# A change to a kernel

A Trainium2 kernel in Tile. Each change is traced through the code before it is run; then its result is given, and at the end why.

## The inputs

From the reference program:

~~~python
D_MODEL = 1024
BATCH = 1
SEQ = 256
DEPTH = 2
MIX_W = D_MODEL // 4
N_BRANCH = 4
CHUNK = 64
EPS = 1e-6
ROPE_BASE = 10000.0
CONV_K = 4
RET_HEADS = 4
RET_DK = MIX_W // RET_HEADS
RET_DV = MIX_W // RET_HEADS
SSD_HEADS = 4
SSD_P = MIX_W // SSD_HEADS
SSD_N = 128
SSD_GROUPS = 2
SSD_CONV_CH = MIX_W + 2 * SSD_GROUPS * SSD_N
GLA_HEADS = 4
GLA_DK = MIX_W // (2 * GLA_HEADS)
GLA_DV = MIX_W // GLA_HEADS
GLA_RANK = 16
GLA_TAU = 16.0
ML_HEADS = 4
ML_DK = MIX_W // ML_HEADS
ML_DV = MIX_W // ML_HEADS
D_FF = 2816
N_EXPERTS = 8
TOP_K = 2
EXPERT_FF = 2816
IN_SIZES = (
    MIX_W, MIX_W, MIX_W, MIX_W,
    MIX_W, SSD_CONV_CH, SSD_HEADS,
    GLA_HEADS * GLA_DK, GLA_HEADS * GLA_DK, MIX_W, MIX_W, GLA_RANK,
    2 * MIX_W, MIX_W, MIX_W, ML_HEADS, ML_HEADS,
    N_BRANCH * D_MODEL,
)
IN_COLS = sum(IN_SIZES)
Q_BLOCK = 128
NEG_INF = -1e30
MLA_HEADS = 8
QK_NOPE = 64
QK_ROPE = 32
V_HEAD = 64
Q_LORA = 256
KV_LORA = 128
ROPE_THETA = 10000.0
POOL_GROUPS = 4
def setup_inputs(seed=0):
    out = dict(first_inputs(seed))
    for name, value in second_inputs(seed + 1).items():
        if name != "x":
            out[name + "_2"] = value
    return out
def setup_inputs(seed=0):
    import zlib
    import numpy as np
    out = dict(_drawn_inputs(seed))
    spreads = {}
    factors = {'ret_norm_g': 4.864,
     'gla_norm_g': 2.789,
     'ml_conv_b': 3.07,
     'ml_b_i': 64.0,
     'ml_norm_g': 8.0,
     'g_cq_2': 5.71,
     'g_ckv_2': 3.471}
    for name, (base, spread) in spreads.items():
        noise = np.random.default_rng([zlib.crc32(name.encode()), seed]).standard_normal(out[name].shape)
        drawn = base * np.exp(spread * noise) if base else spread * noise
        out[name] = jnp.asarray(drawn.astype(out[name].dtype))
    for name, factor in factors.items():
        out[name] = (out[name] * factor).astype(out[name].dtype)
    return out
~~~

## The kernel

This version passes the check below. Parts that the changes do not touch are left out, as marked.

~~~python
from contextlib import ExitStack, contextmanager
import numpy as np
import concourse.bass as bass
import concourse.tile as tile
from concourse import mybir
F32 = mybir.dt.float32
F32R = mybir.dt.float32r
I32 = mybir.dt.int32
AF = mybir.ActivationFunctionType
ALU = mybir.AluOpType
AX = mybir.AxisListType
PSUM = bass.MemoryType.PSUM
D = 1024
S = 256
KD = D // 128
FF = 2816
NE = 8
EPS = 1e-6
NEG = -1e30
KH = 2
K2 = KH // 2
def const_tables():
# ... lines 23 to 33 left out
    ang = (t.astype(np.float32)[None, :] * np.tile(inv.astype(np.float32), 4)[:, None]).astype(np.float32)
# ... lines 35 to 59 left out
CBASE = ["U", "L", "ones", "before", "iota1"]
CONE = ["caus", "mneg", "qcos", "qsin", "kcos", "ksin", "gsub", "gblk", "hmask", "bmask"]
CTWO = ["mcos", "msin", "rcnt"]
def pack(parts):
    off, cols, n = {}, [], 0
    for name, a in parts:
        a = np.asarray(a)
        if a.shape[0] < 128:
            a = np.concatenate([a, np.zeros((128 - a.shape[0], a.shape[1]), a.dtype)], 0)
        off[name] = (n, a.shape[1])
        n += a.shape[1]
        cols.append(a)
    return np.ascontiguousarray(np.concatenate(cols, 1)), off
def fm(v):
    return np.ascontiguousarray(v.reshape(-1, 128).T)
def bc(v):
    return np.broadcast_to(v.reshape(1, -1), (128, v.size))
GAINS = [("mix_norm_g", 0), ("mix_norm_g", 1), ("ffn_norm_g", 0), ("ffn_norm_g", 1), ("final_norm_g", None),
# ... lines 78 to 100 left out
class Net:
    def __init__(self, ctx, tc, A, offs, stop=None):
        self.tc, self.nc, self.A, self.offs, self.stop = tc, tc.nc, A, offs, stop
        nc = tc.nc
        self.const = ctx.enter_context(tc.tile_pool(name="const", bufs=1))
        self.wp = ctx.enter_context(tc.tile_pool(name="wp", bufs=1))
        self.act = ctx.enter_context(tc.tile_pool(name="act", bufs=1))
        self.ps = ctx.enter_context(tc.tile_pool(name="ps", bufs=4, space=PSUM))
        lead = self.const.tile([128, A["lead"].shape[1]], F32, name="lead")
        self.x = [self.const.tile([128, D], F32, name=f"x{t}") for t in range(2)]
        self.xss = self.new_ss()
        self.cb = self.const.tile([128, A["cbase"].shape[1]], F32, name="cbase")
# ... lines 113 to 125 left out
        self.cone = self.const.tile([128, 1], F32, name="cone1")
        nc.vector.memset(self.cone, 1.0)
    def mm(self, name="mm"):
        return self.ps.tile([128, 512], F32, tag="mm", name=name)
    def sm(self, name="sm"):
        return self.ps.tile([128, 512], F32, tag="sm", name=name)
    def wload(self, src, width=512):
        nc = self.nc
        srcs = src if isinstance(src, list) else [src]
        k = srcs[0].shape[0] // 128
        n = sum(a.shape[1] for a in srcs)
        out = []
        with self.prio(WPRIO):
            raw = self.wp.tile([128, RAWCOLS], F32, tag="raw", name="raw", bufs=RAWBUFS)
            rv = raw[:, :k * n].rearrange("p (k c) -> p k c", k=k)
            c = 0
            for a in srcs:
                nc.sync.dma_start(rv[:, :, c:c + a.shape[1]], a.rearrange("(k p) c -> p k c", p=128))
                c += a.shape[1]
            for kk in range(k):
                row = []
                for c in range(0, n, width):
                    m = min(width, n - c)
                    hi = self.wp.tile([128, 512], F32R, tag="whi", name="whi", bufs=SPBUFS)
                    lo = self.wp.tile([128, 512], F32R, tag="wlo", name="wlo", bufs=SPBUFS)
                    self.split(hi[:, :m], lo[:, :m], rv[:, kk, c:c + m])
                    row.append((hi, lo))
                out.append(row)
        return out
    @contextmanager
    def prio(self, p):
        old = self.tc.cur_priority
        self.tc.cur_priority = p
        yield
        self.tc.cur_priority = old
    def mm3(self, out, a, b, start, stop):
        mm = self.nc.tensor.matmul
        mm(out, a[0], b[0], start=start, stop=False)
        mm(out, a[1], b[0], start=False, stop=False)
        mm(out, a[0], b[1], start=False, stop=stop)
    def split(self, hi, lo, src, scale=None):
        nc = self.nc
        if scale is None:
            nc.scalar.copy(hi, src)
            nc.vector.tensor_tensor(lo, src, hi.bitcast(F32), ALU.subtract)
        else:
            nc.scalar.activation(hi, src, AF.Copy, scale=scale)
            nc.vector.scalar_tensor_tensor(lo, src, scale, hi.bitcast(F32), ALU.mult, ALU.subtract)
    def rstd(self, ss, inv_n, pool, tag, mul=1.0):
        nc = self.nc
        n = ss.shape[-1]
        v, y, u, z = [pool.tile([128, n], F32, tag="rs" + tag + a, name="rs" + a, bufs=2) for a in "vyuz"]
# ... lines 178 to 190 left out
    def gain(self, src):
        g = self.T([128, D], "gain")
        with self.prio(CPRIO):
            self.nc.sync.dma_start(g, src.partition_broadcast(128))
        return g
    def sumsq(self, src, ss, junk):
        self.nc.scalar.activation(junk[:, :src.shape[-1]], src, AF.Square, accum_out=ss)
    def sq_half(self, src, ss, c, scale=1.0):
        junk = self.act.tile([128, 512], F32, tag="junk", name="junk", bufs=2)
        self.nc.scalar.activation(junk, src, AF.Square, scale=scale, accum_out=ss[:, c:c + 1])
    def new_ss(self):
        return [self.act.tile([128, 2], F32, tag=f"xss{t}", name="xss", bufs=2) for t in range(2)]
    def rstd_of(self, ss):
        s = self.act.tile([128, 1], F32, tag="nss", name="nss", bufs=2)
        self.tt(s, ss[:, 0:1], ss[:, 1:2], ALU.add)
        return self.rstd(s, 1.0 / D, self.act, "n")
    def norm_begin(self, g):
        self.ng = g
        self.nhT = [self.act.tile([128, KD, S], F32R, tag=f"hT{i}", name=f"hT{i}") for i in range(2)]
    def norm_tile(self, t):
        nc, hT, g = self.nc, self.nhT, self.ng
        ts = slice(t * 128, (t + 1) * 128)
        for q in range(0, KD, 4):
            p = self.sm("pT")
            for k in range(4):
                nc.tensor.transpose(p[:, k * 128:(k + 1) * 128], self.x[t][:, (q + k) * 128:(q + k + 1) * 128],
                                    self.ident)
            for k in range(4):
                self.split(hT[0][:, q + k, ts], hT[1][:, q + k, ts], p[:, k * 128:(k + 1) * 128],
                           g[:, q + k:q + k + 1])
    def norm_scale(self, rs=None, feat=True):
        nc = self.nc
        rr = self.act.tile([128, 4], F32, tag="rr", name="rr", bufs=2)
        if rs is None:
            s = self.act.tile([128, 2], F32, tag="nss2", name="nss2", bufs=2)
# ... lines 226 to 230 left out
        if feat:
            rb = self.act.tile([128, S], F32, tag="rb", name="rb", bufs=2)
            dg = self.act.tile([128, S], F32, tag="dg", name="dg")
# ... lines 234 to 242 left out
    def keep_t(self, out, p, t):
        self.nc.scalar.activation(out, p, AF.Copy, scale=self.r[t])
    def keep_f(self, out, p):
        n = p.shape[-1] // S
        rb = self.rb[:p.shape[0]]
        if n == 1:
            self.tt(out, p, rb, ALU.mult)
        else:
            self.tt(out.rearrange("p (a s) -> p a s", a=n), p.rearrange("p (a s) -> p a s", a=n),
                    rb.unsqueeze(1).to_broadcast([p.shape[0], n, S]), ALU.mult)
    def to_T(self, hT, h, t, n, scale=None):
        nc = self.nc
        for q in range(0, n, 4):
            m = min(4, n - q)
            p = self.sm("pT")
            for k in range(m):
                nc.tensor.transpose(p[:, k * 128:(k + 1) * 128], h[:, (q + k) * 128:(q + k + 1) * 128], self.ident)
            pv = p[:, :m * 128].rearrange("p (k i) -> p k i", k=m)
            self.split(hT[0][:, q:q + m, t * 128:(t + 1) * 128], hT[1][:, q:q + m, t * 128:(t + 1) * 128], pv,
                       scale)
    def tok(self, hT, k, t):
        return (hT[0][:, k, t * 128:(t + 1) * 128], hT[1][:, k, t * 128:(t + 1) * 128])
    def gemm(self, hT, src, parts, by_tile=False):
        nc = self.nc
        nK = src.shape[0] // 128
        outs = []
        for p in parts:
            if p[0] == "t":
                outs.append([self.mm(), self.mm()])
            else:
                outs.append(None)
        nf = sum(p[0] == "f" for p in parts)
        fb = self.fb = [self.mm() for _ in range((nf + 1) // 2)]
        j = 0
        for i, p in enumerate(parts):
            if p[0] == "f":
                outs[i] = fb[j // 2][:, (j % 2) * S:(j % 2 + 1) * S]
                j += 1
        if by_tile:
            ws = [self.wload(src[k0 * 128:(k0 + KH) * 128, :]) for k0 in range(0, nK, KH)]
            for t in range(2):
                for k in range(nK):
                    hi, lo = ws[k // KH][k % KH][0]
                    for p, o in zip(parts, outs):
                        cs = slice(p[1], p[1] + p[2])
                        self.mm3(o[t][:, :p[2]], self.tok(hT, k, t), (hi[:, cs], lo[:, cs]), k == 0, k == nK - 1)
            return outs
        for k0 in range(0, nK, KH):
            nk = min(KH, nK - k0)
            w = self.wload(src[k0 * 128:(k0 + nk) * 128, :])
            self.gemm_half(hT, w, k0, nk, nK, parts, outs)
        return outs
    def gemm_half(self, hT, w, k0, nk, nK, parts, outs):
        for kk in range(nk):
            k = k0 + kk
            hi, lo = w[kk][0]
            st, sp = k == 0, k == nK - 1
            jf = 0
            for p, o in zip(parts, outs):
                if p[0] == "t":
                    c0, n = p[1], p[2]
                    for t in range(2):
                        self.mm3(o[t][:, :n], self.tok(hT, k, t),
                                 (hi[:, c0:c0 + n], lo[:, c0:c0 + n]), st, sp)
                else:
                    self.mmf(o, p[1](hi), p[1](lo), hT, k, st and jf % 2 == 0, sp)
                    jf += 1
    def T(self, shape, tag, dt=F32, bufs=1):
        return self.mx.tile(shape, dt, tag=tag, name=tag, bufs=bufs)
    def slot(self, shape, name):
        return self.view(self.mx.tile([128, 512], F32, tag="slot", name=name, bufs=NSLOT), shape)
    def eslot(self, shape, name):
        return self.view(self.mx.tile([128, 512], F32, tag="eslot", name=name, bufs=NESLOT), shape)
    @staticmethod
    def view(t, shape):
        n = int(np.prod(shape[1:]))
        v = t[:shape[0], :n]
        if len(shape) == 3:
            return v.rearrange("p (a b) -> p a b", a=shape[1])
        if len(shape) == 4:
            return v.rearrange("p (a b c) -> p a b c", a=shape[1], b=shape[2])
        return v
    def P(self, name):
        o, w = self.offs[self.pp_name][name + str(self.layer)]
        return self.pp[:, o:o + w]
    def half(self, name):
        o, w = self.offs[self.pp_name][name + str(self.layer)]
        o -= self.offs[self.pp_name]["ssd_conv_b" + str(self.layer)][0]
        return self.convh[:, o:o + w]
    def tt(self, out, a, b, op):
        self.nc.vector.tensor_tensor(out, a, b, op)
    def silu2(self, out, src):
        self.nc.scalar.activation(out, src, AF.Tanh, scale=0.5)
        self.nc.vector.scalar_tensor_tensor(out, out, 1.0, src, ALU.add, ALU.mult)
    def log_sig_parts(self, z, tag, scale=1.0):
        nc = self.nc
        shp = list(z.shape)
        m0, e, ln = [self.T(shp, tag + n) for n in "mel"]
        nc.vector.tensor_scalar(m0, z, 0.0, scale, ALU.min, ALU.mult)
        nc.scalar.activation(e, z, AF.Abs)
        nc.scalar.activation(e, e, AF.Exp, scale=-1.0)
        nc.scalar.activation(ln, e, AF.Ln, bias=self.cone[:, 0:1])
        return m0, e, ln
    def conv_silu(self, src, w, b, taps, out):
        nc = self.nc
        acc = self.T([128, S], "cva", bufs=2)
        sg = self.T([128, S], "cvs", bufs=2)
        nc.scalar.activation(acc, src, AF.Identity, bias=b, scale=w[:, taps - 1:taps])
        for s in range(1, taps):
            nc.vector.scalar_tensor_tensor(acc[:, s:], src[:, :S - s], w[:, taps - 1 - s:taps - s],
                                           acc[:, s:], ALU.mult, ALU.add)
        nc.scalar.activation(sg, acc, AF.Tanh)
        nc.vector.scalar_tensor_tensor(out, sg, 1.0, acc, ALU.add, ALU.mult)
    def head_out(self, o, gate, g, tag, add=0.0):
        nc = self.nc
        sq = self.slot([128, 8, 64], "hsq")
        ss = self.T([128, 8], "hss", bufs=2)
        y = self.slot([128, 8, 64], "hy")
        o8 = o.rearrange("p (a d) -> p a d", d=64)
        nc.scalar.activation(sq, o8, AF.Square)
        nc.vector.tensor_reduce(ss, sq, AX.X, ALU.add)
        r = self.rstd(ss, 1.0 / 64, self.mx, "h", 0.5)
        self.tt(y, o8, r.unsqueeze(2).to_broadcast([128, 8, 64]), ALU.mult)
        yf = y.rearrange("p a d -> p (a d)")
        nc.vector.scalar_tensor_tensor(yf, gate, add, yf, ALU.add, ALU.mult)
        return self.br_T(y.rearrange("p (t a) d -> p t (a d)", t=2), g, 2, tag)
    def br_T(self, y, g, n, tag):
        nc = self.nc
        hl = [self.T([128, n, S], f"{tag}{i}", F32R) for i in range(2)]
        for q in range(0, n, 2):
            p = self.sm("pT")
            for k in range(2):
                for t in range(2):
                    nc.tensor.transpose(p[:, k * S + t * 128:k * S + t * 128 + 128],
                                        y[:, t, (q + k) * 128:(q + k + 1) * 128], self.ident)
            if g is None:
                pv = p.rearrange("p (k s) -> p k s", k=2)
                self.split(hl[0][:, q:q + 2, :], hl[1][:, q:q + 2, :], pv)
            else:
                for k in range(2):
                    self.split(hl[0][:, q + k, :], hl[1][:, q + k, :], p[:, k * S:(k + 1) * S],
                               g[:, q + k:q + k + 1])
        return hl
    def retention(self, qk, vg):
        nc, K = self.nc, self.K
# ... lines 388 to 447 left out
    def ssd(self, szp, xb, bcp, dt):
# ... lines 449 to 463 left out
        R = [self.slot([128, 4, 128], "sR") for _ in range(2)]
# ... lines 465 to 487 left out
        for blk in range(3):
# ... lines 489 to 494 left out
            G = self.slot([128, 2, 2, 128], "sG")
# ... lines 496 to 513 left out
        for t in range(2):
            self.sumsq(y[:, t], ss[:, t:t + 1], sm_[t])
        r = self.rstd(ss, 1.0 / 1024, self.mx, "s", 0.5)
        for t in range(2):
            nc.vector.tensor_scalar(y[:, t], y[:, t], r[:, t:t + 1], None, ALU.mult)
        return self.br_T(y, self.P("ssd_norm_g"), 2, "ys")
    def gla(self, qp, kp, vg, gap):
        nc, K, C = self.nc, self.K, self.C
# ... lines 522 to 533 left out
        m0, _, ln = self.log_sig_parts(p[:, :S], "gl", 1.0 / 16)
# ... lines 535 to 583 left out
        A = []
# ... lines 585 to 612 left out
    def mlstm(self, qkp, vo, lf, ip):
# ... lines 614 to 623 left out
        R = [self.slot([128, 4, 128], "mR") for _ in range(2)]
# ... lines 625 to 633 left out
        m = self.T([128, 2, 4], "mm_")
        mx = self.T([128, 3, 4], "mmx")
        nc.vector.tensor_copy(m.rearrange("p t h -> p (t h)"), pc[:, :8])
        mneg = K["mneg"].unsqueeze(1).to_broadcast([128, 4, 128])
        dms = []
        for blk in range(3):
# ... lines 640 to 645 left out
            else:
                nc.tensor.matmul(p, C["U"], R[blk // 2], start=True, stop=True)
                self.tt(dm, p.rearrange("p (h j) -> p h j", h=4), mneg, ALU.add)
            nc.vector.tensor_reduce(mx[:, blk], dm, AX.X, ALU.max)
            self.tt(m[:, (blk + 1) // 2], m[:, (blk + 1) // 2], mx[:, blk], ALU.max)
            dms.append(dm)
        nm = self.T([128, 2, 4], "mnm")
# ... lines 653 to 658 left out
        for t in range(2):
            nj = 128 * (t + 1)
            for par in range(2):
                p = self.sm()
                r0 = slice(64 * par, 64 * par + 64)
                for hh in range(2):
                    nc.tensor.matmul(p[:, hh * nj:hh * nj + nj], us[0][r0, hh, t * 128:t * 128 + 128], us[1][r0, hh, :nj],
                                     start=True, stop=True)
                pv = p[:, :2 * nj].rearrange("p (h j) -> p h j", h=2)
# ... lines 668 to 678 left out
        nc.scalar.activation(em, nm, AF.Exp)
        nc.vector.scalar_tensor_tensor(den, den, -1.0, den, ALU.mult, ALU.max)
        self.tt(den, den, em, ALU.max)
        nc.vector.reciprocal(den, den)
        sT = []
# ... lines 684 to 694 left out
        for h in range(4):
# ... lines 696 to 698 left out
            nc.tensor.matmul(o[:, os_], sT[2][:, h], v[1][:, hs], start=False, stop=True)
        hh = self.slot([128, 8, 64], "mh")
        self.tt(hh, o.rearrange("p (a d) -> p a d", d=64),
                den.rearrange("p t h -> p (t h)").unsqueeze(2).to_broadcast([128, 8, 64]), ALU.mult)
        return self.head_out(hh.rearrange("p a d -> p (a d)"), gate.rearrange("p t c -> p (t c)"),
                             self.P("ml_norm_g"), "ym", 1.0)
    def gates(self, wg):
        sig = []
        for c in range(2):
            o = self.gemm(self.hT, wg[:, c * 512:(c + 1) * 512], [("t", 0, 512)])[0]
            for t in range(2):
                g = self.T([128, 512], "gate", bufs=NGATE)
                self.nc.scalar.activation(g, o[t], AF.Tanh, scale=self.rh[t])
                sig.append(g)
        return sig
    def merge(self, sig, y, wbr, nk, merged, first, last):
        nc = self.nc
        ws = [self.wload(wbr[k0 * 128:(k0 + K2) * 128, :]) for k0 in range(0, nk, K2)]
        for t in range(2):
            for c in range(2):
                p = self.mm()
                for k in range(nk):
                    self.mm3(p, self.tok(y, k, t), ws[k // K2][k % K2][c], k == 0, k == nk - 1)
                g = sig[c * 2 + t]
                mt = merged[t][:, c * 512:(c + 1) * 512]
                if first:
                    nc.vector.scalar_tensor_tensor(mt, g, 1.0, p, ALU.add, ALU.mult)
                else:
                    nc.vector.scalar_tensor_tensor(g, g, 1.0, p, ALU.add, ALU.mult)
                    (nc.vector if last else nc.gpsimd).tensor_tensor(mt, mt, g, ALU.add)
# ... lines 729 to 732 left out
        def one(k, t, wt, cs=(0, 1)):
            for c in cs:
                self.mm3(ps[t][c], lhs(k, t), wt[0][c], k == 0, k == nK - 1)
        def row(k):
            return self.wload(w[k * 128:(k + 1) * 128, :])
# ... lines 738 to 752 left out
        def last(t, c):
            for k in range(tail, nK):
                one(k, t, ws[k - tail], (c,))
# ... lines 756 to 772 left out
    def adder(self, r=None):
        self.xss = self.new_ss()
        def done(t, c, p):
            xs = self.x[t][:, c * 512:(c + 1) * 512]
            if r is None:
                self.tt(xs, p, xs, ALU.add)
            else:
                self.nc.vector.scalar_tensor_tensor(xs, p, r[t], xs, ALU.mult, ALU.add)
            self.sq_half(xs, self.xss[t], c)
        return done
    def merged_out(self, merged, w, done, nxt, late):
        nc = self.nc
        mT = {}
        for t in range(2):
            for q in range(2):
                p = self.sm("pT")
                for k in range(4):
                    kk = q * 4 + k
                    nc.tensor.transpose(p[:, k * 128:(k + 1) * 128], merged[t][:, kk * 128:(kk + 1) * 128],
                                        self.ident)
                mT[t, q] = [self.eslot([128, 512], "mT").bitcast(F32R) for _ in range(2)]
                self.split(mT[t, q][0], mT[t, q][1], p, 0.5)
        ps = [[self.mm() for c in range(2)] for t in range(2)]
        def lhs(k, t):
            ks = slice(k % 4 * 128, k % 4 * 128 + 128)
            return mT[t, k // 4][0][:, ks], mT[t, k // 4][1][:, ks]
        self.accumulate(ps, lhs, w, done, nxt, late, HEAD)
    def mix1(self, l, nxt):
        nc, A = self.nc, self.A
        self.layer = l
        hT = self.hT
        W = A["w_in"][l]
        def blk(c0):
            return lambda w: w[:, c0:c0 + 128]
        self.load_consts(self.mx, CONE, "cone")
        self.convh = self.T([128, 50], "convh")
        o = self.offs["pone"][f"ssd_conv_b{l}"][0]
        nc.vector.tensor_scalar(self.convh, self.pp[:, o:o + 50], 0.5, None, ALU.mult)
        merged = [self.act.tile([128, D], F32, tag="h", name=f"mg{t}", bufs=2) for t in range(2)]
        y, sig = {}, {}
        def gates(n):
            sig[n] = self.gates(W[:, 3868 + n * 1024:3868 + (n + 1) * 1024])
        def merge(n, first=False):
            self.merge(sig[n], y[n], A["w_branch"][l, n], 2, merged, first, n == 0)
        gvg = self.gemm(hT, W[:, 2332:2844], [("t", 0, 512)], True)[0]
        gvgs = [self.eslot([128, 512], "gvgs") for _ in range(2)]
# ... lines 819 to 827 left out
        nc.scalar.copy(s12, p[:, :56].rearrange("p (t c) -> p t c", t=2))
        gq = self.T([128, S], "gq")
        gk = self.T([128, S], "gk")
        nc.vector.scalar_tensor_tensor(gq, o[1], 32.0 ** -0.5, self.rb, ALU.mult, ALU.mult)
        self.keep_f(gk, o[2])
        dt, lf, ip = self.small_logs([s12[:, t, 16:20] for t in range(2)], [s12[:, t, 20:28] for t in range(2)])
        y[2] = self.gla(gq, gk, gvgs, ga)
        self.gemm(hT, W[:, 2844:3356], [("f", blk(c)) for c in (0, 128, 256, 384)])
        mq = [self.eslot([128, 2, S], "mqr") for _ in range(2)]
        for i in range(2):
            self.keep_f(mq[i].rearrange("p a s -> p (a s)"), self.fb[i])
        ovo = self.gemm(hT, W[:, 3356:3868], [("t", 0, 512)])[0]
        vo = [self.eslot([128, 512], "mvo") for _ in range(2)]
        for t in range(2):
            self.keep_t(vo[t], ovo[t], t)
        y[3] = self.mlstm([mq[i // 2][:, i % 2] for i in range(4)], vo, lf, ip)
        gates(2)
        o = self.gemm(hT, W[:, 1024:1536], [("t", 0, 256), ("f", blk(256)), ("f", blk(384))])
# ... lines 846 to 869 left out
    def ffn(self, w1, w3, w2, done_of, nxt, late):
# ... lines 871 to 873 left out
        G = [self.T([128, FF // 128, S], f"G{i}", F32R) for i in range(2)]
# ... lines 875 to 887 left out
        for c0 in range(256, FF, 512):
            ps = [[self.mm(), self.sm()] for m in range(2)]
            for k0 in range(0, KD, KH):
                for m, w in enumerate((w1, w3)):
                    wt = self.wload(w[k0 * 128:(k0 + KH) * 128, c0:c0 + 512])
                    for kk in range(KH):
                        k = k0 + kk
                        hi, lo = wt[kk][0]
                        for b in range(4):
                            bs = slice(b * 128, b * 128 + 128)
# ... lines 898 to 906 left out
        py = [[self.mm() for c in range(2)] for t in range(2)]
        self.accumulate(py, lambda k, t: self.tok(G, k, t), w2, done_of(self.r), nxt, late)
    def mmf(self, o, wh, wl, hT, k, start, stop):
        mm = self.nc.tensor.matmul
        xh, xl = hT[0][:, k, :], hT[1][:, k, :]
        mm(o, wh, xh, start=start, stop=False, skip_group_check=True)
        mm(o, wl, xh, start=False, stop=False, skip_group_check=True)
        mm(o, wh, xl, start=False, stop=stop, skip_group_check=True)
    def ffn1(self, l, nxt):
        A = self.A
        self.ffn(A["ffn_w1"][0], A["ffn_w3"][0], A["ffn_w2"][0], self.adder, nxt, False)
    def swiglu(self, hT, w1, w3, w2, done):
        nc = self.nc
        G = [self.T([128, FF // 128, 128], f"G{i}", F32R, bufs=2) for i in range(2)]
        for c0 in range(0, FF, 512):
            n = min(512, FF - c0)
            ps = [self.mm() for m in range(2)]
            for k0 in range(0, KD, KH):
                for m, w in enumerate((w1, w3)):
                    wt = self.wload(w[k0 * 128:(k0 + KH) * 128, c0:c0 + n])
                    for kk in range(KH):
                        k = k0 + kk
                        hi, lo = wt[kk][0]
                        self.mm3(ps[m][:, :n], (hT[0][:, k], hT[1][:, k]), (hi[:, :n], lo[:, :n]),
                                 k == 0, k == KD - 1)
# ... lines 932 to 940 left out
        py = [[self.mm() for c in range(2)]]
        self.accumulate(py, lambda k, t: (G[0][:, k, :], G[1][:, k, :]), w2, done)
    def route(self, hT):
# ... lines 944 to 969 left out
        nc.vector.tensor_scalar(sel, sel, 1.5, None, ALU.is_lt)
        mx = self.T([128, 2], "lmx")
        nc.vector.tensor_reduce(mx, lg, AX.X, ALU.max)
        gate = self.T([128, 2, 8], "egate")
        self.tt(gate, lg, mx.unsqueeze(2).to_broadcast([128, 2, 8]), ALU.subtract)
        nc.scalar.activation(gate, gate, AF.Exp)
        self.tt(gate, gate, sel, ALU.mult)
        nc.vector.tensor_reduce(mx, gate, AX.X, ALU.add)
        nc.vector.reciprocal(mx, mx)
        self.tt(gate, gate, mx.unsqueeze(2).to_broadcast([128, 2, 8]), ALU.mult)
        p = self.sm()
        nc.tensor.matmul(p[:, 0:8], C["U"], sel[:, 0], start=True, stop=True)
# ... lines 982 to 987 left out
        cnt = self.T([128, 1], "cnt")
        nc.vector.tensor_reduce(cnt, p[:, 16:24], AX.X, ALU.max)
        ci = self.T([128, 1], "cnti", I32)
        nc.vector.tensor_copy(ci, cnt)
        return sel, gate, pos, ci
    def expert(self, e, base, hs, sel, gate, pos):
        nc, A = self.nc, self.A
        P = self.T([128, 2, 128], "oh", F32R, bufs=2)
        ps = pos
        if base:
            ps = self.T([128, 2, 8], "posb", bufs=2)
            nc.vector.tensor_scalar(ps, pos, -float(base), None, ALU.add)
        for t in range(2):
            nc.vector.tensor_scalar(P[:, t], self.C["iota1"], ps[:, t, e:e + 1], sel[:, t, e:e + 1],
                                    ALU.is_equal, ALU.mult)
        pP = self.sm("pT")
        for t in range(2):
            nc.tensor.transpose(pP[:, t * 128:t * 128 + 128], P[:, t].bitcast(F32), self.ident)
        PT = self.T([128, S], "ohT", F32R, bufs=2)
        nc.scalar.copy(PT, pP[:, :S])
        xg = self.T([128, D], "xg")
        for c in range(2):
            p = self.sm()
            cs = slice(c * 512, (c + 1) * 512)
            for t in range(2):
                for i in range(2):
                    nc.tensor.matmul(p, P[:, t], hs[t][i][:, cs], start=t + i == 0, stop=t + i == 2)
            nc.scalar.copy(xg[:, cs], p)
        gT = [self.T([128, KD, 128], f"xgT{i}", F32R) for i in range(2)]
        self.to_T(gT, xg, 0, KD)
        def done(_, c, py):
            yh = self.T([128, 512], "yeh", F32R)
            yl = self.T([128, 512], "yel", F32R)
            self.split(yh, yl, py)
            for t in range(2):
                p = self.sm()
                nc.tensor.matmul(p, PT[:, t * 128:t * 128 + 128], yh, start=True, stop=False)
                nc.tensor.matmul(p, PT[:, t * 128:t * 128 + 128], yl, start=False, stop=True)
                xs = self.x[t][:, c * 512:(c + 1) * 512]
                nc.vector.scalar_tensor_tensor(xs, p, gate[:, t, e:e + 1], xs, ALU.mult, ALU.add)
        self.swiglu(gT, A["moe_w1"][0, e], A["moe_w3"][0, e], A["moe_w2"][0, e], done)
    def moe(self, l):
# ... lines 1030 to 1033 left out
        for t in range(2):
            f = self.act.tile([128, D], F32, tag="h", name="h", bufs=2)
            h.append([self.T([128, D], f"hs{i}", F32R, bufs=2) for i in range(2)])
            nc.vector.scalar_tensor_tensor(f, self.x[t], self.r[t], g, ALU.mult, ALU.mult)
            self.split(h[t][0], h[t][1], f)
        for e in range(NE):
            self.expert(e, 0, h, sel, gate, pos)
        if OVERFLOW:
            with tc.If(nc.values_load(ci[0:1, 0:1], min_val=0, max_val=S) > CAP):
                for e in range(NE):
                    self.expert(e, 128, h, sel, gate, pos)
    def mla(self, cin, l):
        nc, A = self.nc, self.A
        K = self.K
        wq = [self.wload(A["w_uq"][l, k * 128:(k + 1) * 128, :], 384)[0] for k in range(2)]
        wkv = self.wload(A["w_ukv"][l])[0]
        cq = self.slot([128, 2, 256], "cq")
        ckv = self.slot([128, 2, 128], "ckv")
        ss = self.T([128, 4], "css")
        for t in range(2):
            self.sumsq(cin[t][:, :256], ss[:, t:t + 1], cq[:, t])
            self.sumsq(cin[t][:, 256:384], ss[:, 2 + t:3 + t], ckv[:, t])
        nc.vector.tensor_scalar(ss[:, 2:4], ss[:, 2:4], 2.0, None, ALU.mult)
        r = self.rstd(ss, 1.0 / 256, self.mx, "c")
        for t in range(2):
            nc.vector.tensor_scalar(cq[:, t], cin[t][:, :256], r[:, t:t + 1], None, ALU.mult)
            nc.vector.tensor_scalar(ckv[:, t], cin[t][:, 256:384], r[:, 2 + t:3 + t], None, ALU.mult)
        gq, gk = self.P("g_cq"), self.P("g_ckv")
        cqT = self.br_T(cq, gq, 2, "ycT")
        ckT = [self.T([128, S], f"ckT{i}", F32R) for i in range(2)]
        p = self.sm("pT")
        for t in range(2):
            nc.tensor.transpose(p[:, t * 128:t * 128 + 128], ckv[:, t], self.ident)
        self.split(ckT[0], ckT[1], p[:, :S], gk[:, 0:1])
        cos = K["mcos"].rearrange("p (t d) -> p t d", t=2)
        sin = K["msin"].rearrange("p (t d) -> p t d", t=2)
        def rope(dst, src, t, n):
            shp = [128, n, 16]
            c = cos[:, t].unsqueeze(1).to_broadcast(shp)
            s = sin[:, t].unsqueeze(1).to_broadcast(shp)
            w = self.T([128, 4, 4, 16], "rp", bufs=2)
            self.tt(w[:, 0, :n], src[:, :, 0:16], c, ALU.mult)
            self.tt(w[:, 1, :n], src[:, :, 16:32], s, ALU.mult)
            self.tt(w[:, 2, :n], src[:, :, 16:32], c, ALU.mult)
            self.tt(w[:, 3, :n], src[:, :, 0:16], s, ALU.mult)
            self.tt(dst[:, :, 0:16], w[:, 0, :n], w[:, 1, :n], ALU.subtract)
            self.tt(dst[:, :, 16:32], w[:, 2, :n], w[:, 3, :n], ALU.add)
        qT, kT, v = {}, {}, [self.slot([128, 8, 64], "mlv") for _ in range(2)]
        for t in range(2):
            kr = self.T([128, 1, 32], "krr", bufs=2)
            rope(kr, cin[t][:, 384:416].unsqueeze(1), t, 1)
            for hh in range(2):
                q = self.slot([128, 4, 96], "mq")
                kk = self.slot([128, 4, 96], "mk")
                p = self.sm()
                for k in range(2):
                    hi, lo = wq[k][hh]
                    self.mm3(p[:, :384], self.tok(cqT, k, t), (hi[:, :384], lo[:, :384]), k == 0, k == 1)
                nc.scalar.copy(q, p[:, :384].rearrange("p (h d) -> p h d", d=96))
                p = self.sm()
                tk = slice(t * 128, t * 128 + 128)
                self.mm3(p, (ckT[0][:, tk], ckT[1][:, tk]), wkv[hh], True, True)
                pv = p.rearrange("p (h d) -> p h d", d=128)
                nc.scalar.copy(kk[:, :, :64], pv[:, :, :64])
                nc.scalar.copy(v[t][:, 4 * hh:4 * hh + 4], pv[:, :, 64:])
                rope(q[:, :, 64:], q[:, :, 64:], t, 4)
                nc.gpsimd.tensor_copy(kk[:, :, 64:], kr.to_broadcast([128, 4, 32]))
                for dst, src in ((qT, q), (kT, kk)):
                    p = self.sm("pT")
                    for h in range(4):
                        nc.tensor.transpose(p[:96, h * 128:h * 128 + 128], src[:, h], self.ident)
                    d = dst[t, hh] = self.slot([96, 4, 128], "mT")
                    nc.scalar.copy(d, p[:96].rearrange("p (h i) -> p h i", h=4))
        scale = 96.0 ** -0.5
        mx = self.T([128, 2, 8], "smx")
        sums = self.T([128, 2, 8], "ssum")
        pT = {}
        for t in range(2):
            nj = 128 * (t + 1)
            per = 512 // nj
            for h0 in range(0, 8, per):
                p = self.sm()
                pv = p.rearrange("p (h j) -> p h j", h=per)
                for h in range(per):
                    for jt in range(t + 1):
                        hd = h0 + h
                        nc.tensor.matmul(pv[:, h, jt * 128:jt * 128 + 128], qT[t, hd // 4][:, hd % 4],
                                         kT[jt, hd // 4][:, hd % 4], start=True, stop=jt < t)
                    nc.tensor.matmul(pv[:, h, nj - 128:], self.mrow[:, 0:128], self.mrow[:, 128:256],
                                     start=False, stop=True)
                nc.vector.tensor_reduce(mx[:, t, h0:h0 + per], pv, AX.X, ALU.max)
                nc.vector.tensor_scalar(mx[:, t, h0:h0 + per], mx[:, t, h0:h0 + per], -scale, None, ALU.mult)
                pr = self.slot([128, 512], "prob")
                for h in range(per):
                    hd = h0 + h
                    nc.scalar.activation(pr[:, h * nj:h * nj + nj], pv[:, h], AF.Exp, bias=mx[:, t, hd:hd + 1],
                                         scale=scale, accum_out=sums[:, t, hd:hd + 1])
                pp = self.sm("pT")
                for a in range(4):
                    nc.tensor.transpose(pp[:, a * 128:a * 128 + 128], pr[:, a * 128:a * 128 + 128], self.ident)
                ppT = self.slot([128, 4, 128], "ppT")
                nc.scalar.copy(ppT.rearrange("p a i -> p (a i)"), pp)
                for a in range(4):
                    pT[t, h0 + a * 128 // nj, (a * 128 % nj) // 128] = ppT[:, a]
        nc.vector.reciprocal(sums, sums)
        yl = []
        for t in range(2):
            y = self.slot([128, 8, 64], "ya")
            o = self.sm("mlo")
            for h in range(8):
                for jt in range(t + 1):
                    nc.tensor.matmul(o[:, h * 64:h * 64 + 64], pT[t, h, jt], v[jt][:, h], start=jt == 0, stop=jt == t)
            self.tt(y, o.rearrange("p (h d) -> p h d", h=8), sums[:, t].unsqueeze(2).to_broadcast([128, 8, 64]),
                    ALU.mult)
            yl.append(y)
        yT = [self.T([128, 4, S], f"yaT{i}", F32R) for i in range(2)]
        for t in range(2):
            self.to_T(yT, yl[t].rearrange("p h d -> p (h d)"), t, 4)
        return yT
    def pool(self, z):
        nc, K = self.nc, self.K
        W = 16 + S
        acc = self.slot([128, 2, S], "zacc")
        zs = []
        for b in range(2):
            zp = self.slot([128, W], "zp")
            nc.vector.memset(zp[:, :16], 0.0)
            self.tt(zp[:, 16:], z[:, b], self.rb, ALU.mult)
            zs.append(zp)
        for b in range(2):
            lvl = zs[b]
            n = 2 if b == 0 else 4
            for i in range(n):
                w = 1 << i
                nx = self.slot([128, W], "zl")
                nc.vector.memset(nx[:, :16], 0.0)
                self.tt(nx[:, 16:], lvl[:, 16:], lvl[:, 16 - w:W - w], ALU.add)
                lvl = nx
                if i == n - 2:
                    nc.vector.tensor_copy(acc[:64, b], nx[:64, 16:])
                if i == n - 1:
                    nc.vector.tensor_copy(acc[64:, b], nx[64:, 16:])
        self.tt(acc, acc, K["rcnt"].rearrange("p (b s) -> p b s", b=2), ALU.mult)
        for b in range(2):
            self.tt(acc[:, b], acc[:, b], zs[b][:, 16:], ALU.subtract)
        bd = self.T([128, 2, 128], "pbd")
        nc.vector.memset(bd, 0.0)
        pw = self.P("pool_w").rearrange("p (b d) -> p b d", b=2)
        nc.vector.tensor_copy(bd[:64, :, :64], pw[:64])
        nc.vector.tensor_copy(bd[64:, :, 64:], pw[64:])
        y = [self.T([128, 2, S], f"yb{i}", F32R) for i in range(2)]
        p = self.sm()
        for b in range(2):
            nc.tensor.matmul(p[:, b * S:b * S + S], bd[:, b], acc[:, b], start=True, stop=True)
        for b in range(2):
            self.split(y[0][:, b], y[1][:, b], p[:, b * S:b * S + S], self.P("pool_scale")[:, b:b + 1])
        return y
    def sgu(self, u, v):
# ... lines 1192 to 1194 left out
        for t in range(2):
            self.sumsq(v[:, t], ss[:, t:t + 1], vn[:, t])
        r = self.rstd(ss, 1.0 / 256, self.mx, "g")
        for t in range(2):
            nc.vector.scalar_tensor_tensor(vn[:, t], v[:, t], r[:, t:t + 1], self.P("g_sgu"), ALU.mult, ALU.mult)
# ... lines 1200 to 1208 left out
        for t in range(2):
            for g in range(4):
                gs = slice(g * 64, g * 64 + 64)
                nc.vector.scalar_tensor_tensor(y[:, t, gs], p[:, t * 256 + g * 64:t * 256 + g * 64 + 64],
                                               self.P("sgu_b")[:, g:g + 1], u[:, t, gs], ALU.add, ALU.mult)
        return self.br_T(y, None, 2, "ycT")
    def convb(self, b, c, x):
        nc = self.nc
        z = self.slot([128, 2, S], "cz")
        acc = self.slot([128, 2, S], "cacc")
        self.tt(z, c, x, ALU.mult)
        w = self.P("conv_w").rearrange("p (b k) -> p b k", k=3)
        y = [self.T([128, 2, S], f"yd{i}", F32R) for i in range(2)]
        for i in range(2):
            nc.vector.tensor_scalar(acc[:, i], z[:, i], w[:, i, 2:3], None, ALU.mult)
            for s in (1, 2):
                nc.vector.scalar_tensor_tensor(acc[:, i, s:], z[:, i, :S - s], w[:, i, 2 - s:3 - s], acc[:, i, s:],
                                               ALU.mult, ALU.add)
        self.tt(acc, acc, b, ALU.mult)
        self.split(y[0], y[1], acc)
        return y
    def post_norm(self, g, last=False, r=None):
        nc = self.nc
        f = [self.act.tile([128, D], F32, tag="h", name=f"pn{t}", bufs=2) for t in range(2)]
# ... lines 1233 to 1251 left out
                        self.sq_half(xs, self.xss[t], c)
        return done
    def mix2(self, l, nxt):
        nc, A = self.nc, self.A
        self.layer = l
        hT = self.hT
        W = A["w_in_2"][l]
        def blk(c0):
            return lambda w: w[:, c0:c0 + 128]
        merged = [self.act.tile([128, D], F32, tag="h", name=f"mg{t}", bufs=2) for t in range(2)]
        y = {}
        br = {0: ("w_br_a", 4), 1: ("w_br_b", 2), 2: ("w_br_c", 2), 3: ("w_br_d", 2)}
        sig = {}
        def gates(n):
            sig[n] = self.gates(W[:, 1952 + n * 1024:1952 + (n + 1) * 1024])
        def merge(n, first=False):
            w, nk = br[n]
            self.merge(sig[n], y[n], A[w][l], nk, merged, first, n == 0)
        o = self.gemm(hT, W[:, 0:416], [("t", 0, 416)], True)[0]
        cin = [self.eslot([128, 416], "cin") for _ in range(2)]
        for t in range(2):
            self.keep_t(cin[t], o[t][:, :416], t)
        o = self.gemm(hT, W[:, 416:928], [("t", 256, 256), ("f", blk(0)), ("f", blk(128))])
        su = self.eslot([128, 2, 256], "su")
        sv = self.eslot([128, 2, 256], "sv")
        for t in range(2):
            self.keep_t(su[:, t], o[0][t][:, :256], t)
        y[1] = self.pool(self.fb[0].rearrange("p (b s) -> p b s", b=2))
        o = self.gemm(hT, W[:, 928:1440], [("t", 0, 256), ("f", blk(256)), ("f", blk(384))])
        for t in range(2):
            self.keep_t(sv[:, t], o[0][t][:, :256], t)
        cb = self.eslot([128, 2, S], "cvb")
        self.keep_f(cb.rearrange("p b s -> p (b s)"), self.fb[0])
        y[2] = self.sgu(su, sv)
        self.gemm(hT, W[:, 1440:1952], [("f", blk(c)) for c in (0, 128, 256, 384)])
        cc = self.eslot([128, 2, S], "cvc")
        self.keep_f(cc.rearrange("p b s -> p (b s)"), self.fb[0])
        rb2 = self.rb.unsqueeze(1).to_broadcast([128, 2, S])
        nc.gpsimd.tensor_tensor(cc, cc, rb2, ALU.mult)
        y[3] = self.convb(cb, cc, self.fb[1].rearrange("p (b s) -> p b s", b=2))
        y[0] = self.mla(cin, l)
        for n in (1, 2, 3, 0):
            gates(n)
            merge(n, n == 1)
        self.merged_out(merged, A["w_out_2"][l], self.post_norm(self.gain(A["g_post_mix"][l])), nxt, True)
    def ffn2(self, l, nxt):
        A = self.A
        g = self.gain(A["g_post_ffn"][l])
        self.ffn(A["w_ffn_gate"][l], A["w_ffn_up"][l], A["w_ffn_down"][l],
                 lambda r: self.post_norm(g, nxt is None and self.stop is None, r), nxt, True)
    def load_consts(self, pool, names, key):
        t = pool.tile([128, self.A[key].shape[1]], F32, name=key)
        self.nc.sync.dma_start(t, self.A[key])
        self.K = {n: t[:, self.offs[key][n][0]:sum(self.offs[key][n])] for n in names}
    def load_params(self, pool, key):
        self.pp = pool.tile([128, self.A[key].shape[1]], F32, name=key)
        self.nc.sync.dma_start(self.pp, self.A[key])
        self.pp_name = key
    def phase(self, name, f, *a):
        with self.tc.tile_pool(name=name, bufs=1) as self.mx:
            f(*a)
        return self.stop == name
    def finish(self):
        for t in range(2):
            self.nc.sync.dma_start(self.A["out"][t * 128:(t + 1) * 128, :], self.x[t])
    def first(self):
        tc, nc = self.tc, self.nc
        with tc.tile_pool(name="one", bufs=1) as pool:
            self.load_params(pool, "pone")
            L = self.L
            if self.phase("mix1_0", self.mix1, 0, L["ffn_norm_g0"]) or self.phase("ffn1_0", self.ffn1, 0,
                                                                                L["mix_norm_g1"]):
                return True
            if self.phase("mix1_1", self.mix1, 1, L["ffn_norm_g1"]) or self.phase("moe", self.moe, 1):
                return True
        return False
# ... lines 1328 to 1356 left out
    def second(self):
        with self.tc.tile_pool(name="two", bufs=1) as pool:
            self.load_params(pool, "ptwo")
            self.load_consts(pool, CTWO, "ctwo")
            self.mrow = pool.tile([1, 256], F32, name="mrow")
# ... lines 1362 to 1364 left out
            L = self.L
# ... lines 1366 to 1378 left out
                return self.finish()
            if self.phase("final", self.final_norm):
                return self.finish()
        self.second()
        if self.stop is not None:
            self.finish()
OVERFLOW = True
CAP = 128
RAWCOLS = 512 * KH
NSLOT = 12
NESLOT = 8
NGATE = 4
NPD = 4
RAWBUFS = 8
SPBUFS = 8
WPRIO = 5
XPRIO = -100000
CPRIO = -1
TAIL = 3
LATE = 4
HEAD = 3
_W = ["w_in", "w_branch", "w_out", "ffn_w1", "ffn_w3", "ffn_w2", "moe_w1", "moe_w3", "moe_w2", "mix_norm_g",
      "ffn_norm_g", "final_norm_g"]
# ... lines 1402 to 1426 left out
def build(tc, aps, offs, names, stop=None, only2=False):
    with ExitStack() as ctx:
        A = {k: aps[k] for k in ("lead", "cbase", "cone", "ctwo", "pone", "ptwo", "x", "out")}
        A.update({k: aps[v] for k, v in names.items()})
        net = Net(ctx, tc, A, offs, stop)
        net.only2 = only2
        net.run()
def kernel(**inputs):
# ... lines 1435 to 1439 left out
    for n, a in arr.items():
        feed[f"in_{n}"] = a
        aps[n] = nc.dram_tensor(f"in_{n}", a.shape, mybir.dt.from_np(a.dtype), kind="ExternalInput").ap()
    aps["out"] = nc.dram_tensor("out_x", (S, D), F32, kind="ExternalOutput").ap()
# ... lines 1444 to 1448 left out
~~~

## The check

Each version is built for the chip and then run in the instruction-level simulator with its race detector on. The run must end, and the outputs must be finite and agree with the reference within bounds. A version can fail by a data race, a semaphore race, a deadlock, NaN or inf, wrong values, a read of memory that it has not written, or a refusal by the build. The simulator fills memory that was never written with NaN and refuses most reads of bytes that still belong to an earlier tile. Tile gives a tile its slot at its first write; tiles of one tag take their slots in the order in which the code first writes them, while other ready work may be reordered; a deadlock over slots is found when the kernel is built. The race detector takes semaphore waits and drains, with what follows from them, as order. Queue order serves between TensorE's matmuls and transposes, except in the row-tile case below; on another engine it does not order a compute instruction's write after an earlier compute instruction's read, whatever the distance. It also counts as data races, when nothing orders them, two engines on one PSUM bank and 32-partition quadrant, reads included; two matmuls from different row tiles of one tiling mode into one bank and quadrant; and two Pool instructions in which different Q7 cores both read or both write the same 16 partitions, the cores being counted from each operand's start partition. A wait on an engine's compute instruction covers its earlier compute instructions. Most reads of SBUF or PSUM bytes last written under another tensor's name are refused, padding included.

## Change 1, to the kernel above

~~~diff
--- before.py
+++ after.py
@@ -310,7 +310,9 @@
     def T(self, shape, tag, dt=F32, bufs=1):
         return self.mx.tile(shape, dt, tag=tag, name=tag, bufs=bufs)
     def slot(self, shape, name):
-        return self.view(self.mx.tile([128, 512], F32, tag="slot", name=name, bufs=NSLOT), shape)
+        return self.view(self.mx.tile([128, 512], F32, tag="slot", name=name, bufs=self.nslot), shape)
+    def mslot(self, shape, name):
+        return self.view(self.mx.tile([128, 512], F32, tag="mslot", name=name, bufs=NMSLOT), shape)
     def eslot(self, shape, name):
         return self.view(self.mx.tile([128, 512], F32, tag="eslot", name=name, bufs=NESLOT), shape)
     @staticmethod
@@ -366,9 +368,9 @@
         yf = y.rearrange("p a d -> p (a d)")
         nc.vector.scalar_tensor_tensor(yf, gate, add, yf, ALU.add, ALU.mult)
         return self.br_T(y.rearrange("p (t a) d -> p t (a d)", t=2), g, 2, tag)
-    def br_T(self, y, g, n, tag):
-        nc = self.nc
-        hl = [self.T([128, n, S], f"{tag}{i}", F32R) for i in range(2)]
+    def br_T(self, y, g, n, tag, width=0):
+        nc = self.nc
+        hl = [self.T([128, max(n, width), S], f"{tag}{i}", F32R) for i in range(2)]
         for q in range(0, n, 2):
             p = self.sm("pT")
             for k in range(2):
@@ -804,6 +806,7 @@
         W = A["w_in"][l]
         def blk(c0):
             return lambda w: w[:, c0:c0 + 128]
+        self.nslot = NSLOT
         self.load_consts(self.mx, CONE, "cone")
         self.convh = self.T([128, 50], "convh")
         o = self.offs["pone"][f"ssd_conv_b{l}"][0]
@@ -1042,13 +1045,13 @@
             with tc.If(nc.values_load(ci[0:1, 0:1], min_val=0, max_val=S) > CAP):
                 for e in range(NE):
                     self.expert(e, 128, h, sel, gate, pos)
-    def mla(self, cin, l):
+    def mla_qkv(self, cin, l):
         nc, A = self.nc, self.A
         K = self.K
         wq = [self.wload(A["w_uq"][l, k * 128:(k + 1) * 128, :], 384)[0] for k in range(2)]
         wkv = self.wload(A["w_ukv"][l])[0]
-        cq = self.slot([128, 2, 256], "cq")
-        ckv = self.slot([128, 2, 128], "ckv")
+        cq = self.mslot([128, 2, 256], "cq")
+        ckv = self.mslot([128, 2, 128], "ckv")
         ss = self.T([128, 4], "css")
         for t in range(2):
             self.sumsq(cin[t][:, :256], ss[:, t:t + 1], cq[:, t])
@@ -1059,7 +1062,7 @@
             nc.vector.tensor_scalar(cq[:, t], cin[t][:, :256], r[:, t:t + 1], None, ALU.mult)
             nc.vector.tensor_scalar(ckv[:, t], cin[t][:, 256:384], r[:, 2 + t:3 + t], None, ALU.mult)
         gq, gk = self.P("g_cq"), self.P("g_ckv")
-        cqT = self.br_T(cq, gq, 2, "ycT")
+        cqT = self.br_T(cq, gq, 2, "yaT", 4)
         ckT = [self.T([128, S], f"ckT{i}", F32R) for i in range(2)]
         p = self.sm("pT")
         for t in range(2):
@@ -1078,13 +1081,13 @@
             self.tt(w[:, 3, :n], src[:, :, 0:16], s, ALU.mult)
             self.tt(dst[:, :, 0:16], w[:, 0, :n], w[:, 1, :n], ALU.subtract)
             self.tt(dst[:, :, 16:32], w[:, 2, :n], w[:, 3, :n], ALU.add)
-        qT, kT, v = {}, {}, [self.slot([128, 8, 64], "mlv") for _ in range(2)]
+        qT, kT, v = {}, {}, [self.mslot([128, 8, 64], "mlv") for _ in range(2)]
         for t in range(2):
             kr = self.T([128, 1, 32], "krr", bufs=2)
             rope(kr, cin[t][:, 384:416].unsqueeze(1), t, 1)
             for hh in range(2):
-                q = self.slot([128, 4, 96], "mq")
-                kk = self.slot([128, 4, 96], "mk")
+                q = self.mslot([128, 4, 96], "mq")
+                kk = self.mslot([128, 4, 96], "mk")
                 p = self.sm()
                 for k in range(2):
                     hi, lo = wq[k][hh]
@@ -1102,8 +1105,11 @@
                     p = self.sm("pT")
                     for h in range(4):
                         nc.tensor.transpose(p[:96, h * 128:h * 128 + 128], src[:, h], self.ident)
-                    d = dst[t, hh] = self.slot([96, 4, 128], "mT")
+                    d = dst[t, hh] = self.mslot([96, 4, 128], "mT")
                     nc.scalar.copy(d, p[:96].rearrange("p (h i) -> p h i", h=4))
+        return qT, kT, v
+    def mla(self, qT, kT, v):
+        nc = self.nc
         scale = 96.0 ** -0.5
         mx = self.T([128, 2, 8], "smx")
         sums = self.T([128, 2, 8], "ssum")
@@ -1123,7 +1129,7 @@
                                      start=False, stop=True)
                 nc.vector.tensor_reduce(mx[:, t, h0:h0 + per], pv, AX.X, ALU.max)
                 nc.vector.tensor_scalar(mx[:, t, h0:h0 + per], mx[:, t, h0:h0 + per], -scale, None, ALU.mult)
-                pr = self.slot([128, 512], "prob")
+                pr = self.mslot([128, 512], "prob")
                 for h in range(per):
                     hd = h0 + h
                     nc.scalar.activation(pr[:, h * nj:h * nj + nj], pv[:, h], AF.Exp, bias=mx[:, t, hd:hd + 1],
@@ -1131,14 +1137,14 @@
                 pp = self.sm("pT")
                 for a in range(4):
                     nc.tensor.transpose(pp[:, a * 128:a * 128 + 128], pr[:, a * 128:a * 128 + 128], self.ident)
-                ppT = self.slot([128, 4, 128], "ppT")
+                ppT = self.mslot([128, 4, 128], "ppT")
                 nc.scalar.copy(ppT.rearrange("p a i -> p (a i)"), pp)
                 for a in range(4):
                     pT[t, h0 + a * 128 // nj, (a * 128 % nj) // 128] = ppT[:, a]
         nc.vector.reciprocal(sums, sums)
         yl = []
         for t in range(2):
-            y = self.slot([128, 8, 64], "ya")
+            y = self.mslot([128, 8, 64], "ya")
             o = self.sm("mlo")
             for h in range(8):
                 for jt in range(t + 1):
@@ -1260,6 +1266,7 @@
             return lambda w: w[:, c0:c0 + 128]
         merged = [self.act.tile([128, D], F32, tag="h", name=f"mg{t}", bufs=2) for t in range(2)]
         y = {}
+        self.nslot = NSLOT2
         br = {0: ("w_br_a", 4), 1: ("w_br_b", 2), 2: ("w_br_c", 2), 3: ("w_br_d", 2)}
         sig = {}
         def gates(n):
@@ -1277,6 +1284,7 @@
         for t in range(2):
             self.keep_t(su[:, t], o[0][t][:, :256], t)
         y[1] = self.pool(self.fb[0].rearrange("p (b s) -> p b s", b=2))
+        qkv = self.mla_qkv(cin, l)
         o = self.gemm(hT, W[:, 928:1440], [("t", 0, 256), ("f", blk(256)), ("f", blk(384))])
         for t in range(2):
             self.keep_t(sv[:, t], o[0][t][:, :256], t)
@@ -1289,7 +1297,7 @@
         rb2 = self.rb.unsqueeze(1).to_broadcast([128, 2, S])
         nc.gpsimd.tensor_tensor(cc, cc, rb2, ALU.mult)
         y[3] = self.convb(cb, cc, self.fb[1].rearrange("p (b s) -> p b s", b=2))
-        y[0] = self.mla(cin, l)
+        y[0] = self.mla(*qkv)
         for n in (1, 2, 3, 0):
             gates(n)
             merge(n, n == 1)
@@ -1387,6 +1395,8 @@
 RAWCOLS = 512 * KH
 NSLOT = 12
 NESLOT = 8
+NSLOT2 = 5
+NMSLOT = 11
 NGATE = 4
 NPD = 4
 RAWBUFS = 8
~~~

### Trace

1. The diff, hunk by hunk.
- `slot` takes `bufs=self.nslot`; new `mslot`, tag "mslot", [128, 512] F32, `bufs=NMSLOT`.
- `br_T` gains `width`; `hl` has shape `[128, max(n, width), S]`.
- `mix1` sets `self.nslot = NSLOT` (12).
- `mla` is split; `mla_qkv` puts `cq`, `ckv` in "mslot".
- `cqT` moves from tags "ycT0/1" to "yaT0/1", width 4.
- `v`, `q`, `kk` move to "mslot".
- The `d` tiles (`qT`, `kT`) move to "mslot"; `mla(qT, kT, v)` begins.
- `pr`, `ppT` and `y` move to "mslot".
- `mix2` sets `self.nslot = NSLOT2`.
- `mla_qkv` is called after `pool`; `mla(*qkv)` stays after `convb`.
- `NSLOT2 = 5`, `NMSLOT = 11`.

2. Is `self.nslot` set before each use? Both mixers set it before their first `slot` call. The printed lines of `ffn`, `swiglu`, `expert` and `merged_out` use `T` or `eslot`. Parts of `ffn`, `moe` and `post_norm` are left out. `mix1` runs first and sets the attribute to 12.

3. Can `pool` run with 5 slots of tag "slot"? First writes, with live counts:
- `zp0`, `zp1`: 2. Both are read at the end by `self.tt(acc[:, b], acc[:, b], zs[b][:, 16:], ALU.subtract)`.
- b=0, i=0: `nx0` is 3. Since `i == n - 2`, `acc` is first written: 4.
- b=0, i=1: `nx1` is 5. It reads `nx0`; the copy `acc[64:, b]` reads `nx1`. Both are then free: 3.
- b=1: i=0 gives 4, i=1 gives 5, which frees the i=0 tile. i=2 and i=3 each reach 5 again.

The peak is 5, equal to `NSLOT2`, and every release depends only on earlier instructions. `convb` needs 2. The slot calls of `sgu` are left out.

4. The "yaT" tags. `br_T(cq, gq, 2, "yaT", 4)` writes `hl[i][:, 0:2, :]`, and `tok(cqT, k, t)` reads k = 0, 1 only, so the unwritten chunks 2 and 3 are never read. The later `yT` has the same shape, dtype and `bufs=1`. Its first write, in `to_T`, follows the last read of `cqT` in the t=1, hh=1 `mm3`, which needs nothing from `yT`. `to_T` writes all four chunks for both t before `merge` reads them.

5. "mslot" in `mla_qkv`, 11 slots. `cq` and `ckv` take 2 and are released by the transposes before the loop. Each trip writes `q`, `kk`, `v[t]` (when hh=0), then two `d` tiles.
- (0,0): q, kk, v0, dq, dk; v0 and 2 `d` remain: 3.
- (0,1): 5 remain.
- (1,0): v1 and 2 `d`: 8 remain.
- (1,1): `q` 9, `kk` 10, `dq` 11. `dk` needs a slot; `q` is released by its four transposes, which precede it and need no new slot. `dk` takes it, and `kk` has gone by then, since its transposes come before the copy into `dk`: 10 remain.

The function fits, with 10 long-lived tiles (8 `d`, 2 `v`) and one free slot on exit.

6. "mslot" in `mla`, t=0: `nj = 128`, `per = 4`, h0 = 0 and 4.
- h0=0: the score matmuls read `qT[0, 0]` and `kT[0, 0]` for hd 0..3. `qT[0, 0]` has no later reader and is released: 9. `kT[0, 0]` is read again at t=1 as `kT[jt, hd // 4]`. `pr` 10, `ppT` 11; `pr` is released by its transposes: 10.
- h0=4: `qT[0, 1]` goes: 9. `pr` 10, `ppT` 11, `pr` goes: 10.

Live now: `qT[1, 0]`, `qT[1, 1]`, four `kT`, two `v`, two `ppT` of t=0.

7. t=1: `nj = 256`, `per = 2`, h0 = 0, 2, 4, 6. In written order, the t=0 `ppT` tiles are read only in the final loop.
- h0=0 (hd 0, 1): nothing is released, because hd 2, 3 also read `qT[1, 0]`, `kT[0, 0]`, `kT[1, 0]`. `pr` takes slot 11. Its transposes write PSUM tile `pp` and release `pr`. `ppT` can then take that slot, since `nc.scalar.copy(ppT..., pp)` reads `pp` and not `pr`: 11.
- This corrects the overlap in step 6: `pr` and `ppT` need not coexist.
- h0=2 (hd 2, 3): the score matmuls write an "sm" tile and release three tiles: 8. `pr` 9, goes; `ppT` 9.
- h0=4: `pr` 10, goes; `ppT` 10.
- h0=6: `qT[1, 1]`, `kT[0, 1]`, `kT[1, 1]` go: 7. `ppT` 8.
- Final loop: `y` 9 at t=0, after which two `ppT` go; the second `y` fits.

The peak is 11, equal to `NMSLOT`. The passing code held the same set in 12 slots.

8. Does "sm" (4 banks) close a cycle? Each `p` is released by the Exp activations into `pr`, each `pp` by the copy into `ppT`. At t=1, h0=0, `pr` has its free slot once the earlier `pr` tiles have gone, and `pp` is written in tag order before the h0=2 score tile. That `pp` needs one bank; earlier "sm" tiles are all released by earlier instructions. At h0=2 the score tile needs only a bank. No wait points forward.

9. Weight tags, `SPBUFS = 8`. `wq` has n = 768, width 384: 2 pairs per k, 4 in all. `wkv` has n = 8·128 = 1024: 2 pairs. Six of 8 are held until the last trip, which does not depend on the following `gemm`. That `gemm` takes its pairs afterwards in tag order. A scheduler that runs it early holds "mm" banks, which `mla_qkv` does not use.

10. Moved reads. `cin` is written by `keep_t` before `mla_qkv`; `K["mcos"]` and the parameters are loaded in `second`. `cin` is now released earlier, which eases "eslot". `rstd` tiles have their own tags with `bufs=2`. Operands and engines are unchanged, and Tile draws the dependencies for each new tile.

11. SBUF space in the `mix2` pool. Slots go from 12 to 5 + 11 = 16 tiles of 2048 bytes: +8192 bytes per partition. "ycT" is still used by `sgu`, and "yaT" was already [128, 4, 256], so nothing shrinks. The Trainium skill, page "SBUF — State Buffer", gives about 208 KiB usable per partition. Printed part in KiB, without `mrow` (1) and the tiles under 1 KiB: `wp` 32 + 32 = 64; `act` hT 16, h 8, junk 4, rb and dg 3 = 31; x 8; `mix2` slots 32, eslot 16, gate 8, gain 4, yb 4, ycT 4, yd 4, yaT 8, ckT 2, rp 2, pbd 1 = 85. The sum is 188. `lead`, `cbase`, `ptwo`, `ctwo` and the tiles of `sgu` are left out, so the total cannot be formed. About 20 KiB remain for them. `ctwo` holds `rcnt` (512 columns, 2 KiB) and two small tables.

12. Weighing. Both slot counts meet their limits exactly (5 and 11), and each release depends only on instructions written earlier. No fault is certain from the printed lines. The possible ones are lack of SBUF space after 8 KiB of growth, then a slot deadlock in the unseen part of `sgu` or in `mla`. The riskiest new access is the write of `ppT` at t=1, h0=0, with all 11 slots taken; the transposes of `pr` into `pp` close it by releasing `pr` first. The version is expected to pass.

Verdict before the run: it passes the check (chance of passing: 66 in 100).

### Result

The version passed the check.

## Why change 1 passed

A near version deadlocked:

~~~text
DeadlockException: Deadlock detected!
Tile prob_29239 (needed by I-29240, InstActivation from kernel.py::1132) is waiting for a slot of tag 'mslot' of pool 'mix2_0' (bufs=10); all of that tag's slots are held by mT_29058, mT_29096, mT_29135, mT_29142, mT_29173, mT_29180, mlv_29012, mlv_29013, ppT_29205, ppT_29228.
Tile whi_30235 (needed by I-30237, InstTensorCopy from kernel.py::169) is waiting for a slot of tag 'whi' (without tag= or offset=, a tile's tag is its name) of pool 'wp' (bufs=8); all of that tag's slots are held by whi_30133, whi_30137, whi_30143, whi_30147, whi_30191, whi_30195, whi_30213, whi_30217.
[cut]
~~~

From that version to this one:

~~~diff
--- before.py
+++ after.py
@@ -369,7 +369,7 @@
         nc.vector.scalar_tensor_tensor(yf, gate, add, yf, ALU.add, ALU.mult)
         return self.br_T(y.rearrange("p (t a) d -> p t (a d)", t=2), g, 2, tag)
-    def br_T(self, y, g, n, tag):
-        nc = self.nc
-        hl = [self.T([128, n, S], f"{tag}{i}", F32R) for i in range(2)]
+    def br_T(self, y, g, n, tag, width=0):
+        nc = self.nc
+        hl = [self.T([128, max(n, width), S], f"{tag}{i}", F32R) for i in range(2)]
         for q in range(0, n, 2):
             p = self.sm("pT")
@@ -1046,5 +1046,5 @@
                 for e in range(NE):
                     self.expert(e, 128, h, sel, gate, pos)
-    def mla(self, cin, l):
+    def mla_qkv(self, cin, l):
         nc, A = self.nc, self.A
         K = self.K
@@ -1063,5 +1063,5 @@
             nc.vector.tensor_scalar(ckv[:, t], cin[t][:, 256:384], r[:, 2 + t:3 + t], None, ALU.mult)
         gq, gk = self.P("g_cq"), self.P("g_ckv")
-        cqT = self.br_T(cq, gq, 2, "ycT")
+        cqT = self.br_T(cq, gq, 2, "yaT", 4)
         ckT = [self.T([128, S], f"ckT{i}", F32R) for i in range(2)]
         p = self.sm("pT")
@@ -1108,4 +1108,7 @@
                     d = dst[t, hh] = self.mslot([96, 4, 128], "mT")
                     nc.scalar.copy(d, p[:96].rearrange("p (h i) -> p h i", h=4))
+        return qT, kT, v
+    def mla(self, qT, kT, v):
+        nc = self.nc
         scale = 96.0 ** -0.5
         mx = self.T([128, 2, 8], "smx")
@@ -1282,5 +1285,5 @@
             self.keep_t(su[:, t], o[0][t][:, :256], t)
         y[1] = self.pool(self.fb[0].rearrange("p (b s) -> p b s", b=2))
-        y[0] = self.mla(cin, l)
+        qkv = self.mla_qkv(cin, l)
         o = self.gemm(hT, W[:, 928:1440], [("t", 0, 256), ("f", blk(256)), ("f", blk(384))])
         for t in range(2):
@@ -1295,4 +1298,5 @@
         nc.gpsimd.tensor_tensor(cc, cc, rb2, ALU.mult)
         y[3] = self.convb(cb, cc, self.fb[1].rearrange("p (b s) -> p b s", b=2))
+        y[0] = self.mla(*qkv)
         for n in (1, 2, 3, 0):
             gates(n)
@@ -1392,6 +1396,6 @@
 NSLOT = 12
 NESLOT = 8
-NSLOT2 = 6
-NMSLOT = 10
+NSLOT2 = 5
+NMSLOT = 11
 NGATE = 4
 NPD = 4
~~~

The tightest place is tag "mslot" in `mla` at t=1, h0=0, and the line that keeps it right is `NMSLOT = 11`. Ten tiles are live there: `qT[1, 0]`, `qT[1, 1]`, four `kT`, two `v`, and the two `ppT` of t=0. `pr = self.mslot([128, 512], "prob")` needs an eleventh slot.

None of the ten can be released first. Their last readers are later score matmuls or the final loop's matmuls into `o = self.sm("mlo")`. These write "sm" tiles that come after this group's `pp` in first-write order, and `pp` is written from `pr`. The ordering rule is the check's; the count comes from the code.

The near version had `NMSLOT = 10`. Its message shows `prob_29239` waiting with `bufs=10`, held by six `mT`, two `mlv` and two `ppT`: the same ten by kind. The wait of `whi_30235` is likely a consequence of that stall.

With 11 slots, `pr` gets the last one. Its transposes into `pp` release it, and `ppT`, copied from `pp`, takes that slot. The scores at h0=2 then release three tiles, leaving 8.

The slot given up, `NSLOT2 = 5`, equals the peak of `pool`: two `zp`, `acc` and two `nx`. A chip run: not run.

The trace in hindsight. Step 7 decided it: ten live tiles plus `pr` at t=1, h0=0 make 11, and `ppT` reuses the slot of `pr`. The near version's holder list matches the live set at the end of step 6. Three counts in the trace are loose, without effect on the verdict. Step 5 has `q` still held at `dq 11`, but the transposes of `q` come before the copy into `dq`, so ten slots do there, and the near version got past that point with ten. Step 7 has `y` at 9 before two `ppT` go, but the matmuls into `o` that read those `ppT` come before the first write of `y`. Step 9 has six weight pairs held until the last trip, but the three pairs for hh=0 have their last reader in the t=1, hh=0 trip. The overlap of `pr` and `ppT` counted in step 6 was corrected in step 7. The peak of 5 in step 3 and the 188 KiB in step 11 both recount. Steps 2 and 3 rested on left-out lines of `run`, `ffn`, `moe`, `post_norm` and `sgu`; step 11 on unprinted table sizes. The pass settles both open doubts for the build: the 8192 added bytes fit, and `sgu` runs within 5 slots.

To carry over. When tiles move to a new tag with its own `bufs`, count the live tiles at each first write, trip by trip, up to each tile's last reader. Check that the release a waiting tile needs does not sit behind that tile in another tag's first-write order.
